# A change to a kernel

A Trainium2 kernel in raw Bass. Each change is traced through the code before it is run; then its result is given, and at the end why.

## The inputs

From the reference program:

~~~python
D_MODEL = 1024
BATCH = 1
SEQ = 128
DEPTH = 2
DEC_BATCH = 1
DEC_SEQ = 128
PAST_LEN = 128
F32 = jnp.float32
GRID_W = 64
HEAD_DIM = 64
HEADS_PER_GROUP = D_MODEL // (4 * HEAD_DIM)
MIX_WIDTH = 4 * HEADS_PER_GROUP * HEAD_DIM
WIN_HEADS = HEADS_PER_GROUP
WIN_KV_HEADS = WIN_HEADS // 2
WINDOW = 128
BLOCK = 128
DIFF_HEADS = HEADS_PER_GROUP
DIFF_HALF = HEAD_DIM // 2
MLA_HEADS = HEADS_PER_GROUP
MLA_Q_RANK = 3 * D_MODEL // 16
MLA_KV_RANK = D_MODEL // 8
MLA_NOPE = HEAD_DIM
MLA_ROPE = HEAD_DIM // 2
MLA_VDIM = HEAD_DIM
NA_HEADS = HEADS_PER_GROUP
NA_ROWS = 8
NA_COLS = 16
D_FF = ((8 * D_MODEL // 3 + 127) // 128) * 128
N_EXPERTS = 8
TOP_K = 2
D_FF_EXPERT = 7 * D_MODEL // 2
ROPE_THETA = 10000.0
EPS = 1e-6
NEG_INF = -1e30
DENSE_KEY_LIMIT = 2048
Q_BLOCK = 128
IN_WIDTH = sum(IN_SIZES)
kernel_name = 'hybrid_diffusion_parallel_heads_step'
~~~

The reference program's inputs, by name, type and shape:

~~~text
x_prompt: float32 [1, 128, 1024]
x_sample: float32 [1, 128, 1024]
cache_win_k: float32 [1, 2, 2, 128, 64]
cache_win_v: float32 [1, 2, 2, 128, 64]
cache_diff_k: float32 [1, 2, 4, 128, 64]
cache_diff_v: float32 [1, 2, 4, 128, 64]
cache_mla_ckv: float32 [1, 2, 128, 128]
cache_mla_kpe: float32 [1, 2, 128, 32]
cache_na_k: float32 [1, 2, 4, 128, 64]
cache_na_v: float32 [1, 2, 4, 128, 64]
c: float32 [1, 1024]
c_ctx: float32 [1024]
w_ada: float32 [2, 1024, 6144]
b_ada: float32 [2, 6144]
norm_mix_pre: float32 [2, 1024]
norm_mix_post: float32 [2, 1024]
norm_ffn_pre: float32 [2, 1024]
norm_ffn_post: float32 [2, 1024]
w_in: float32 [2, 1024, 2400]
w_o: float32 [2, 1024, 1024]
win_sink: float32 [2, 4]
diff_lq1: float32 [2, 32]
diff_lk1: float32 [2, 32]
diff_lq2: float32 [2, 32]
diff_lk2: float32 [2, 32]
diff_subln: float32 [2, 64]
mla_q_norm: float32 [2, 192]
mla_kv_norm: float32 [2, 128]
mla_wuq: float32 [2, 192, 384]
mla_wukv: float32 [2, 128, 512]
na_rpb: float32 [2, 4, 15, 31]
ffn_w_gate: float32 [1, 1024, 2816]
ffn_w_up: float32 [1, 1024, 2816]
ffn_w_down: float32 [1, 2816, 1024]
moe_router: float32 [1, 1024, 8]
moe_w_gate: float32 [1, 8, 1024, 3584]
moe_w_up: float32 [1, 8, 1024, 3584]
moe_w_down: float32 [1, 8, 3584, 1024]
~~~

## The kernel

This version passes the check below. Parts that the changes do not touch are left out, as marked.

~~~python
import math
from contextlib import ExitStack
import numpy as np
import concourse.bass as bass
from concourse import mybir
F32 = mybir.dt.float32
F32R = mybir.dt.float32r
I32 = mybir.dt.int32
ALU = mybir.AluOpType
ACT = mybir.ActivationFunctionType
AX = mybir.AxisListType.X
P = 128
# ... lines 13 to 32 left out
CAP = P
# ... lines 34 to 162 left out
def program(nc, ins, outs):
# ... lines 164 to 167 left out
    with ExitStack() as ctx:
# ... lines 169 to 254 left out
        ps = ctx.enter_context(nc.psum_tensor("ps", [P, 8, 512], F32))
# ... lines 256 to 295 left out
        m_col0, m_lhi, m_llo, m_idx, m_hrow, m_grow, m_rows, m_sum = (sem(n) for n in ("moe_last_cols0", "moe_last_y_hi", "moe_last_y_lo", "moe_idx", "moe_h_stored", "moe_rows_gathered", "moe_y_rows_written", "moe_sum_loaded"))
# ... lines 297 to 386 left out
        def _(sp):
            def slot_free(r):
# ... lines 389 to 391 left out
                if before is None:
                    sp.wait_ge(lo_done, r - NRAW - MOE_R + MOE_U + 1)
                elif before[0] == "ada":
                    sp.wait_ge(ada_used, ada_end(*before[1:]))
                else:
                    sp.wait_ge(lo_done, SPLIT.index(before) + 1)
            def fetch(slot, dst, src):
                sp.dma_start(dst, src).then_inc(raw_in[slot], 16)
            def rows4(r, src, rows0, cols, col0):
                slot_free(r)
                fetch(r % NRAW, raw[:, r % NRAW, 0:4 * cols].rearrange("p (k n) -> p k n", k=4),
                      src[rows0:rows0 + 512, col0:col0 + cols].rearrange("(k p) n -> p k n", p=P))
            def ffn_gu(slot, f, h):
                for i, w in enumerate((fwg, fwu)):
                    fetch(slot, raw[:, slot, :].rearrange("p (k n) -> p k n", k=4)[:, :, 256 * i:256 * i + 256],
                          w[0, 512 * h:512 * h + 512, 256 * f:256 * f + 256].rearrange("(k p) n -> p k n", p=P))
            def ffn_d(slot, f):
                fetch(slot, raw[:, slot, :].rearrange("p (t n) -> p t n", t=2),
                      fwd[0, bass.ds(256 * f, 256), :].rearrange("(t p) n -> p t n", p=P))
            def load(r):
                what, l, n = STREAM[r]
                if what == "ada":
                    rows4(r, w_ada[l], 512 * (n % 2), 512, 512 * (n // 2))
                elif what == "win":
                    rows4(r, w_in[l], 512 * (n % 2), WIN_N, WIN_N * (n // 2))
                elif what == "wo":
                    rows4(r, w_o[l], 512 * (n % 2), 512, 512 * (n // 2))
                else:
                    slot_free(r)
                    f, k = (n + 1) // 3, (n + 1) % 3
                    if n < 2:
                        ffn_gu(r % NRAW, 0, n)
                    elif n == 3 * NFF - 1:
                        ffn_d(r % NRAW, NFF - 1)
                    elif k < 2:
                        ffn_gu(r % NRAW, f, k)
                    else:
                        ffn_d(r % NRAW, f - 1)
            for r in range(MOE_R):
                load(r)
            def moe_gu(slot, w, e, j, h):
                fetch(slot, raw[:, slot, :].rearrange("p (k n) -> p k n", k=4),
                      w[0, bass.ds(e, 1), 512 * h:512 * h + 512, bass.ds(512 * j, 512)]
                      .rearrange("a (k p) n -> p (a k) n", p=P))
            def moe_d(slot, e, j, h):
                fetch(slot, raw[:, slot, :].rearrange("p (t n) -> p t n", t=2),
                      mwd[0, bass.ds(e, 1), bass.ds(512 * j + 256 * h, 256), :]
                      .rearrange("a (t p) n -> p (a t) n", p=P))
            def moe_pass(p):
                b = MOE_U + p * 42 * NE
                def free(t, c):
                    sp.wait_ge(lo_done, 6 * t + (c - NRAW + 1))
                def expert(e, first):
                    for k, w in ((0, mwg), (2, mwu)):
                        for h in range(2):
                            if first:
                                slot_free(raw_of(b + k + h))
                            else:
                                free(7 * e, b + k + h)
                            moe_gu(raw_of(b + k + h) % NRAW, w, e, 0, h)
                    def block(j, first):
                        for k, w in ((0, mwg), (2, mwu)):
                            for h in range(2):
                                c = b + 4 + k + h
                                if first:
                                    slot_free(raw_of(c))
                                else:
                                    free(7 * e + (j - 1), c)
                                moe_gu(raw_of(c) % NRAW, w, e, j, h)
                        for h in range(2):
                            c = b + 8 + h
                            if first:
                                slot_free(raw_of(c))
                            else:
                                free(7 * e + (j - 1), c)
                            moe_d(raw_of(c) % NRAW, e, j - 1, h)
                    if first:
                        block(1, True)
                    with sp.Fori(2 if first else 1, NJ) as j:
                        block(j, False)
                    for h in range(2):
                        free(7 * e, b + 40 + h)
                        moe_d(raw_of(b + 40 + h) % NRAW, e, NJ - 1, h)
                expert(0, True)
                with sp.Fori(1, NE) as e:
                    expert(e, False)
# ... lines 478 to 484 stand in the diff
                sp.dma_start(y[0], x[:, s, :]).then_inc(out_x, 16)
            sp.wait_ge(out_x, 32)
            for l in range(DEPTH):
                sp.wait_ge(out_ctx[l], NOUT)
        @block.gpsimd
        def _(pool):
            steps = [0]
            def link(i):
                steps[0] += 1
                i.then_inc(pool_step, 1)
                pool.wait_ge(pool_step, steps[0])
            pool.dma_start(rows_c[0:8, :], c_ctx.rearrange("(k n) -> k n", k=KT)).then_inc(in_c, 16)
            pool.dma_start(rows_c[8:16, :], c_lat[0].rearrange("(k n) -> k n", k=KT)).then_inc(in_c, 16)
            pool.dma_start(cst[:, 0:C_FIRST], consts[:, 0:C_FIRST]).then_inc(in_cst, 16)
            pool.dma_start(x[:, 0, :], x_prompt[0]).then_inc(in_x[0], 16)
            pool.dma_start(x[:, 1, :], x_sample[0]).then_inc(in_x[1], 16)
            for i, v in enumerate((n_mix_pre, n_mix_post, n_ffn_pre, n_ffn_post)):
                pool.dma_start(rows_g[16 * i:16 * i + 16, :], v.rearrange("l (k n) -> (l k) n", k=KT)).then_inc(in_g, 16)
            pool.dma_start(rows_b, b_ada.rearrange("l (k n) -> (l k) n", n=P)).then_inc(in_g, 16)
            def rstd(dst, ssq, eps, done):
                n = ssq.shape[-1]
                link(pool.tensor_scalar(ssq, ssq, eps, None, ALU.add))
                pool.tensor_tensor(dst, ssq, cst[:, C_NEGH:C_NEGH + 1].to_broadcast([P, n]), ALU.pow).then_inc(done, 1)
            def norm_rstd(l, which, s):
                q = 4 * l + 2 * which + s
                pool.wait_ge(nsq, q + 1)
                rstd(stat[:, 3 * q + 2:3 * q + 3], stat[:, 3 * q:3 * q + 1], D * EPS, nrs)
            def post_half(l, s):
                o = 24 + 3 * (4 * l + s)
                pool.wait_ge(psq, sq_count(l, 0, s, 0))
                link(pool.tensor_scalar(stat[:, 120 + o // 3:121 + o // 3], stat[:, o:o + 1], D * EPS, None, ALU.add))
            def post_rstd(l, which, s):
                q = 4 * l + 2 * which + s
                o = 24 + 3 * q
                pool.wait_ge(psq, sq_count(l, which, s, 1))
                if which:
                    rstd(stat[:, o + 2:o + 3], stat[:, o:o + 1], D * EPS, prs)
                else:
                    rstd(stat[:, o + 2:o + 3], stat[:, o + 1:o + 2], stat[:, 120 + o // 3:121 + o // 3], prs)
            def gate_store(n):
                pool.wait_ge(g_evac, n + 1)
                pool.dma_start(g_dram[n].rearrange("s t c -> t s c"), g_cols[:, :, :]).then_inc(g_out, 16)
                pool.wait_ge(g_out, 16 * (n + 1))
            def gate_load(n, s):
                if n % 2:
                    pool.wait_ge(nT, 4 * n + 2 * s + 2)
                else:
                    pool.wait_ge(oT, n + s + 1)
                pool.dma_start(xn[:, s, :], bass.AP(tensor=g_dram[n].tensor, offset=s * D, ap=[[0, P], [1, D]])).then_inc(g_in[s], 16)
            def layer_loads(l):
                q = in_layer[l]
                if l:
                    pool.wait_ge(o_evac, 10)
                else:
                    pool.wait_ge(hi_done, 3)
                    pool.dma_start(cst[:, C_FIRST:C_N], consts[:, C_FIRST:C_N]).then_inc(in_tables, 16)
                for dst, src in ((kcache[:, K_WK:K_WK + 128], cwk), (kcache[:, K_DK:K_DK + 256], cdk),
                                 (kcache[:, K_NK:K_NK + 256], cnk), (vcache[:, V_W:V_W + 128], cwv),
                                 (vcache[:, V_D:V_D + 256], cdv), (vcache[:, V_N:V_N + 256], cnv)):
                    pool.dma_start(dst.rearrange("p (h d) -> p h d", d=HD),
                                   src[0, l].rearrange("h t d -> t h d")).then_inc(q, 16)
                pool.dma_start(kcache[:, K_CKV:K_CKV + 128], cckv[0, l]).then_inc(q, 16)
                pool.dma_start(kcache[:, K_KPE:K_KPE + 32], ckpe[0, l]).then_inc(q, 16)
                for i in range(2):
                    src = wuq_d[l, 96 * i:96 * i + 96, :].rearrange("p (h d) -> p h d", h=4)
                    o = 384 * i
                    pool.dma_start(wuq[0:96, o:o + 256].rearrange("p (h d) -> p h d", h=4), src[:, :, 0:HD]).then_inc(q, 16)
                    pool.dma_start(wuq[0:96, o + 256:o + 384].rearrange("p (h d) -> p h d", h=4), src[:, :, HD:96]).then_inc(q, 16)
                src = wukv_d[l].rearrange("p (h d) -> p h d", h=4)
                pool.dma_start(wukv[:, 0:256].rearrange("p (h d) -> p h d", h=4), src[:, :, 0:HD]).then_inc(q, 16)
                pool.dma_start(wukv[:, 256:512].rearrange("p (h d) -> p h d", h=4), src[:, :, HD:P]).then_inc(q, 16)
                for o, n, v in ((R_SINK, 4, win_sink), (R_LAM, 32, lq1), (R_LAM + 32, 32, lk1), (R_LAM + 64, 32, lq2),
                                (R_LAM + 96, 32, lk2), (R_SUB, 64, subln), (R_QN, QR, q_norm), (R_KVN, P, kv_norm)):
                    pool.dma_start(par[:, o:o + n], bcast_row(v, l, n)).then_inc(q, 16)
                for qr in range(2):
                    for kr in range(2):
                        first = (l * 4 * RPB_R + kr - qr + 7) * RPB_C - (GRID_W - 1) + NA_COLS - 1
                        pool.dma_start(bm[64 * qr:64 * qr + 64, :].rearrange("p (h k) -> p h k", h=4)[:, :, 64 * kr:64 * kr + 64],
                                       bass.AP(tensor=rpb.tensor, offset=first,
                                               ap=[[1, 64], [RPB_R * RPB_C, 4], [1, 64]])).then_inc(q, 16)
# ... lines 565 to 654 left out
        def _(act):
# ... lines 656 to 873 left out
            def last_round():
                b = MOE_U + 42 * (NE - 1)
                act.wait_ge(m_rows, 48 + 16 * (NE - 1))
                for q in range(2):
# ... lines 878 to 881 left out
                    act.activation(y_hi[:, 512 * q:512 * q + 512], ps[:, 2 + q, :], ACT.Copy, scale=gates_e[:, NE - 1:NE]).then_inc(m_lhi, 1)
# ... lines 883 to 908 left out
                    norm_hi(1, 0, 0)
                    norm_scale(1, 0, 1)
                    norm_h(1, 0, 1)
                    norm_hi(1, 0, 1)
                    rows(1, 2)
                    act.wait_ge(out_ctx[0], NOUT)
                def c_sq(s):
                    act.wait_ge(win_evac[s], NWIN * l + NWIN - 1)
                    o, r = 192 * s, 48 + 6 * (2 * l + s)
                    act.activation(xn[:, 0, o:o + QR], proj[s][:, CQ:CQ + QR], ACT.Square, accum_out=stat[:, r:r + 1])
                    act.activation(otmp[:, 128 * s:128 * s + P], proj[s][:, CKV:CKV + P], ACT.Square,
                                   accum_out=stat[:, r + 1:r + 2]).then_inc(csq, 1)
                for j in range(NWIN):
                    split_to(min(win_u(l, j) + 3, win_u(l, NWIN)) if l else (6, 7, 8, 9, 10)[j])
                    if j == NWIN - 1:
                        c_sq(1)
                    act.wait_ge(win_mm0, NWIN * l + j + 1)
                    for dst, src in proj_copies(0, j):
                        last = act.activation(dst, src, ACT.Copy)
                    last.then_inc(win_evac[0], 1)
                    if j == NWIN - 2:
                        c_sq(0)
                        act.activation(kp4[0].rearrange("p (h d) -> p h d", h=4),
                                       proj[0][:, KPE:KPE + 32].unsqueeze(1).to_broadcast([P, 4, 32]), ACT.Copy).then_inc(kp4_ready[0], 1)
                    split_to(min(win_u(l, j) + 4, win_u(l, NWIN)) if l else (6, 7, 8, 10, 10)[j])
                split_to(wo_u(l, 0) + 1)
                for s, step in FIRST_BY[0]:
                    prep(l, s, step)
                exps(l, 0)
                act.wait_ge(lam_s, l + 1)
                act.activation(lam[:, 2:4], lam[:, 0:2], ACT.Exp).then_inc(lam_e, 1)
                rows(l, 2 + l)
                exps(l, 1)
                for i in range(10):
                    if i % 2:
                        probs_T_keys1(l, i)
                    if i < 8 and (i % 2, LATER[i // 2]) in LATER_BY[0]:
                        prep(l, i % 2, LATER[i // 2])
                    if i + 2 < 10:
                        exps(l, i + 2)
                    if l == 0 and i == 3:
                        rows(0, 3)
                    if i == 7:
                        split_to(wo_u(l, 0) + 3)
                gate_cols(l, 0, 6)
                if l == 0:
                    rows(0, 4)
                for s in range(2):
                    act.wait_ge(oT, 2 * l + s + 1)
                    act.activation(x_hi[:, s, :].rearrange("p (a b) -> p a b", a=2), o_T(s), ACT.Copy).then_inc(o_hi, 1)
                    if l and s == 0:
                        rows(1, 4)
                post_half(l, 0, 0)
                split_to(wo_u(l, 0) + 4)
                post_half(l, 1, 0)
                act.wait_ge(out_ctx[l], NOUT)
                if l == 0:
                    split_to(wo_u(l, 2) + 2)
                post_half(l, 0, 1)
                norm_sq(l, 1, 0)
                if l:
                    post_half(l, 1, 1)
                norm_scale(l, 1, 0)
                if l == 0:
                    post_half(l, 1, 1)
                if l:
                    norm_sq(l, 1, 1)
                norm_h(l, 1, 0)
                if l == 0:
                    norm_hi(l, 1, 0)
                    norm_sq(l, 1, 1)
                norm_scale(l, 1, 1)
                rows(l, 5)
                norm_h(l, 1, 1)
                if l == 0:
                    norm_hi(l, 1, 1)
                    rows(1, 1)
                    split_to(FFN_U + 3)
                    ffn()
            route()
# ... lines 989 to 995 stand in the diff
            last_round()
            for h in range(2):
                for s in range(2):
                    last_sq(h, s)
        @block.vector
        def _(dve):
            steps, split = [0], [0]
            def link(i):
                steps[0] += 1
                i.then_inc(dve_step, 1)
                dve.wait_ge(dve_step, steps[0])
            def lo(t, c):
                dve.wait_ge(hi_done, 6 * t + (c + 1))
                if prev_in_slot(c) is not None:
                    dve.wait_ge(used, 6 * t + prev_in_slot(c) + 1)
                n = slice(0, width(c))
                dve.tensor_sub(split_lo(c, n), raw[:, raw_of(c) % NRAW, n], split_hi(c, n)).then_inc(lo_done, 1)
            def split_to(end):
                for u in range(split[0], end):
                    lo(0, u)
                split[0] = max(split[0], end)
            def b2(v, n):
                return v.unsqueeze(2).to_broadcast([P, v.shape[1], n])
            dve.memset(h_hi[:, :].bitcast(F32), 0.0).then_inc(fill_ready, 1)
            link(dve.memset(cond[:, :, :, :], 0.0))
            dve.wait_ge(cond_T, 1)
            for i in range(2):
                last = dve.tensor_copy(cond[:, :, i, 2 * i:2 * i + 2], ps[:, 6, 0:16].rearrange("p (s k) -> p k s", s=2))
            last.then_inc(cond_ready, 1)
            def init_columns():
                dve.wait_ge(init_T, 1)
                dve.tensor_scalar(gcol[:, :, :, :], ps[:, 2, 0:64].rearrange("p (a l k) -> p a l k", a=4, l=DEPTH), math.sqrt(D), None, ALU.mult)
                dve.tensor_copy(bcol[:, :, :, :], ps[:, 2, 128:224].rearrange("p (l a k) -> p l a k", l=DEPTH, a=6)).then_inc(init_cols, 1)
                dve.wait_ge(init_cols, 1)
            sections = [0]
            def section(l, k):
                sections[0] += 1
                assert SECTIONS[sections[0] - 1] == (l, k)
                dve.wait_ge(col_T, sections[0])
                src = col_ps(l, k).rearrange("p (t i s) -> p i t s", i=2, s=2)
                def col(v):
                    return v.rearrange("p (i t) -> p i t", i=2).unsqueeze(3).to_broadcast([P, 2, 4, 2])
                def two(v):
                    return v.rearrange("p (i t) s -> p i t s", i=2)
                if l == 0 and k < 2:
                    n = slice(4 - 4 * k, 8 - 4 * k)
                    dve.tensor_tensor(mod[:, 0, 0, n, :], src[:, 1], b2(bcol[:, 0, 0, n], 2), ALU.add)
                    link(dve.tensor_tensor(mtmp[:, n, :], src[:, 0], b2(bcol[:, 0, 1, n], 2), ALU.add))
                    dve.scalar_tensor_tensor(out=mod[:, 0, 1, n, :], in0=mtmp[:, n, :], scalar=1.0, in1=b2(gcol[:, 0, 0, n], 2),
                                             op0=ALU.add, op1=ALU.mult).then_inc(mod_ready, 1)
                elif k % 3 == 0:
                    dve.tensor_tensor(two(mod[:, l, k, :, :]), src, col(bcol[:, l, k, :]), ALU.add).then_inc(mod_ready, 1)
                else:
                    link(dve.tensor_tensor(two(mtmp[:, :, :]), src, col(bcol[:, l, k, :]), ALU.add))
                    g = gcol[:, {1: 0, 2: 1, 4: 2, 5: 3}[k], l, :]
                    dve.scalar_tensor_tensor(out=mod[:, l, k, :, :], in0=mtmp[:, :, :], scalar=1.0 if k % 3 == 1 else 0.0,
                                             in1=b2(g, 2), op0=ALU.add, op1=ALU.mult).then_inc(mod_ready, 1)
                dve.wait_ge(mod_ready, sections[0])
            def norm_h(l, which, s):
                q = 4 * l + 2 * which + s
                h = h_of(l, which)[s]
                dve.wait_ge(nT, 2 * q + 1)
                for k in range(4):
                    last = dve.tensor_scalar(h[:, P * k:P * k + P], ps[:, T_bank(l, which, s), P * k:P * k + P],
                                             mod[:, l, 3 * which + 1, k, s:s + 1], mod[:, l, 3 * which, k, s:s + 1],
                                             ALU.mult, ALU.add)
                last.then_inc(nh[0], 1)
            def norm_lo(l, which, s, halves=(0, 1)):
                q = 4 * l + 2 * which + s
                for h in halves:
                    n = slice(512 * h, 512 * h + 512)
                    dve.wait_ge(nhi, half_count(q, h))
                    dve.tensor_sub(x_lo[:, s, n], h_of(l, which)[s][:, n], x_hi[:, s, n]).then_inc(nlo, 1)
            def rope(v, g, w):
                cc, sc = (C_COS64, C_SIN64) if w == 64 else (C_COS32, C_SIN32)
                n = g * w
                t1, t2 = xn[:, 1, 0:n], xn[:, 1, 512:512 + n]
                cos = cst[:, cc:cc + w].unsqueeze(1).to_broadcast([P, g, w])
                sin = cst[:, sc:sc + w].rearrange("p (a b m) -> p a b m", a=2, b=2)
                v4 = v.rearrange("p (g a b m) -> p g a b m", g=g, a=2, b=2)
# ... lines 1076 to 1225 left out
            def route():
# ... lines 1227 to 1252 left out
                dve.tensor_scalar(pos[:, 1, :, 0:NE], tmp, 1.0 + CAP, None, ALU.subtract)
# ... lines 1254 to 1360 left out
            def last_rest():
                for q in range(2):
                    dve.wait_ge(m_lhi, q + 1)
# ... lines 1364 to 1416 left out
                        link(rope(proj[1][:, KPE:KPE + 32], 1, 32))
                        dve.wait_ge(in_layer[l], N_LAYER)
                        dve.tensor_copy(kp4[2].rearrange("p (h d) -> p h d", h=4),
                                        kcache[:, K_KPE:K_KPE + 32].unsqueeze(1).to_broadcast([P, 4, 32])).then_inc(kp4_ready[1], 1)
                        dve.tensor_copy(kp4[1].rearrange("p (h d) -> p h d", h=4),
                                        proj[1][:, KPE:KPE + 32].unsqueeze(1).to_broadcast([P, 4, 32])).then_inc(roped, 1)
                        for s in range(2):
                            dve.wait_ge(crs, 2 * l + s + 1)
                            r = 48 + 6 * (2 * l + s)
                            for o, n, g, c in ((CQ, QR, R_QN, 4), (CKV, P, R_KVN, 5)):
                                v = proj[s][:, o:o + n]
                                last = dve.scalar_tensor_tensor(out=v, in0=v, scalar=stat[:, r + c:r + c + 1], in1=par[:, g:g + n],
                                                                op0=ALU.mult, op1=ALU.mult)
                            last.then_inc(cnorm, 1)
                        dve.wait_ge(cnorm, 2 * l + 2)
                for i in range(2):
                    o = R_LAM + 64 * i
                    last = dve.tensor_tensor_reduce(out=xn[:, 1, 512 + 32 * i:544 + 32 * i], in0=par[:, o:o + 32], in1=par[:, o + 32:o + 64],
                                                    scale=1.0, scalar=0.0, op0=ALU.mult, op1=ALU.add, accum_out=lam[:, i:i + 1])
                last.then_inc(lam_s, 1)
                for step in ("A", "B0", "B1", "D"):
                    prep(l, step)
                soft_pre(l, 0)
                soft_pre(l, 1)
                for step in ("BM", "C1"):
                    prep(l, step)
                dve.wait_ge(lam_e, l + 1)
                link(dve.scalar_tensor_tensor(out=lam[:, 4:5], in0=lam[:, 3:4], scalar=-lam_init, in1=lam[:, 2:3],
                                              op0=ALU.add, op1=ALU.subtract))
                link(dve.tensor_scalar(par[:, R_SUB:R_SUB + 64], par[:, R_SUB:R_SUB + 64], (1.0 - lam_init) * math.sqrt(HD), None, ALU.mult))
                for i in range(10):
                    soft_T(l, i)
                    if i + 1 < 10 and ITEMS[(i + 1) // 2] in ("B0", "B1"):
                        soft_diff(l, i + 1)
                    if i + 2 < 10:
                        soft_pre(l, i + 2)
                    if i in (1, 3):
                        prep(l, LATER[i // 2])
                    if i in ITEM_COLS[l]:
                        section(*ITEM_COLS[l][i])
                    if i == 9:
                        split_to(wo_u(l, 0) + 2)
                        out_lo(l, 0)
                    soft_out(l, i)
                    if i in (6, 7):
                        s = i - 6
                        n = 2 * l + s
                        dve.wait_ge(drs, n + 1)
                        o4 = xn[:, s, 256:512].rearrange("p (h d) -> p h d", h=4)
                        st = 80 + 12 * n
                        link(dve.tensor_tensor(o4, o4, b2(stat[:, st:st + 4], HD), ALU.mult))
                        dve.tensor_tensor(o4, o4, par[:, R_SUB:R_SUB + 64].unsqueeze(1).to_broadcast([P, 4, HD]),
                                          ALU.mult).then_inc(o_ready, 1)
                split_to(wo_u(l, 0) + 3)
                out_lo(l, 1)
                section(l, 4)
                gated(l, 0, 0, 0)
                split_to(wo_u(l, 0) + 4)
                gated(l, 0, 1, 0)
                if l == 0:
                    split_to(wo_u(l, 2) + 2)
                gated(l, 0, 0, 1)
                residual(l, 0, 0)
                gated(l, 0, 1, 1)
                if l:
                    residual(l, 0, 1)
                dve.wait_ge(out_ctx[l], NOUT)
                norm_h(l, 1, 0)
                if l == 0:
                    residual(l, 0, 1)
                    norm_lo(l, 1, 0)
                    split_to(wo_u(l, 2) + 2)
                norm_h(l, 1, 1)
                if l == 0:
                    norm_lo(l, 1, 1)
                    split_to(FFN_U + 3)
                    ffn()
            section(1, 5)
            split_to(MOE_U + 1)
            route()
# ... lines 1497 to 1503 stand in the diff
                dve.wait_ge(m_acc, 2 * NE + 2)
                dve.memset(ps[:, 2:6, :], 0.0).then_inc(ps_zero, 1)
                dve.wait_ge(ps_zero, 1)
            last_rest()
            dve.wait_ge(m_sum, 32)
            for h in range(2):
                for s in range(2):
                    dve.wait_ge(m_c, 2 * h + s + 1)
                    a = acc[s][:, 512 * h:512 * h + 512]
                    dve.tensor_add(a, a, ps[:, 4 - 2 * s + h, :]).then_inc(acc_ready, 1)
            for s in range(2):
                dve.wait_ge(g_in[s], 64)
                dve.wait_ge(acc_ready, 3 + s)
                last_ssq_of(s)
                link(dve.tensor_mul(xn[:, s, :], acc[s], xn[:, s, :]))
            for s in range(2):
                residual(1, 1, s)
        @block.tensor
        def _(pe):
            def products(t, c, tiles):
                pe.wait_ge(hi_done, 6 * t + (c + 1))
                for out, xh, xl, w, start, stop in tiles:
                    pe.matmul(out, xh, split_hi(c, w), start=start, stop=False, skip_group_check=True)
                    last = pe.matmul(out, xl, split_hi(c, w), start=False, stop=False, skip_group_check=True)
                last.then_inc(hi_used, 1)
                pe.wait_ge(lo_done, 6 * t + (c + 1))
                for out, xh, xl, w, start, stop in tiles:
                    last = pe.matmul(out, xh, split_lo(c, w), start=False, stop=stop, skip_group_check=True)
                last.then_inc(used, 1)
            def products_of(s, c, tiles):
                if s == 0:
                    pe.wait_ge(hi_done, c + 1)
                for out, xh, xl, w, start, stop in tiles:
                    pe.matmul(out, xh, split_hi(c, w), start=start, stop=False, skip_group_check=True)
                    last = pe.matmul(out, xl, split_hi(c, w), start=False, stop=False, skip_group_check=True)
                if s:
                    last.then_inc(hi_used, 1)
                else:
                    pe.wait_ge(lo_done, c + 1)
                for out, xh, xl, w, start, stop in tiles:
                    last = pe.matmul(out, xh, split_lo(c, w), start=False, stop=stop, skip_group_check=True)
                if s:
                    last.then_inc(used, 1)
                return last
            def xcols(s, k):
                return x_hi[:, s, P * k:P * k + P], x_lo[:, s, P * k:P * k + P]
            def fill(n):
                for _ in range(n):
                    pe.matmul(ps[:, 3, :], h_hi[:, 0:P], h_hi[:, :], start=True, stop=True, skip_group_check=True)
            pe.wait_ge(fill_ready, 1)
            fill(12)
            pe.wait_ge(in_cst, 16)
            pe.wait_ge(cond_silu, 1)
            pe.transpose(ps[:, 6, 0:16], rows_s, ident(16)).then_inc(cond_T, 1)
            def ada(l, n):
                at, i, first, last_of = section_of(l, n)
                r, h, m = AT["ada", l, n], n % 2, SECTIONS.index(at)
                if first:
                    same = [i for i in range(m) if row_bank(i) == row_bank(m)]
                    if same:
                        pe.wait_ge(row_evac, same[-1] + 1)
                    if row_bank(m) == 1:
                        pe.wait_ge(mod_ready, m)
                pe.wait_ge(raw_in[r % NRAW], landed(r))
                for kt in range(4):
                    last = pe.matmul(row_ps(m)[CG * kt:CG * kt + CG, :], cond[:, 4 * h + kt, i, :],
                                     raw[:, r % NRAW, 512 * kt:512 * kt + 512], start=first, stop=last_of)
                last.then_inc(ada_used, 1)
            def columns(l, k):
                m = SECTIONS.index((l, k))
                pe.wait_ge(row_evac, m + 1)
                if m:
                    pe.wait_ge(mod_ready, m)
                for kt in range(4):
                    last = pe.matmul(col_ps(l, k)[:, 4 * kt:4 * kt + 4], mrow[:, m % 2, P * kt:P * kt + P],
                                     cst[:, C_SEL:C_SEL + 4], start=True, stop=True)
                last.then_inc(col_T, 1)
            def cols(k, n):
                return slice(n * k, n * k + n)
            def norm_T(l, which, s, halves=(0, 1)):
                q = 4 * l + 2 * which + s
                for k in (4 * h + i for h in halves for i in range(4)):
                    if k % 4 == 0:
                        pe.wait_ge(nxn, 2 * q + k // 4 + 1)
                    last = pe.transpose(ps[:, T_bank(l, which, s) + k // 4, cols(k % 4, P)], xn[:, s, cols(k, P)], ident())
                    if k % 4 == 3:
# ... lines 1590 to 1884 left out
            def moe(p):
# ... lines 1886 to 1956 left out
                def combine_last():
                    pe.wait_ge(m_back, 1)
                    for h in range(2):
                        pe.wait_ge(m_lhi, h + 1)
# ... lines 1961 to 2008 left out
                        down_last(7 * e, b + 40, n0 + (NJ - 1))
                    else:
                        down(7 * e, b + 40, n0 + (NJ - 1), final=True)
                if p == 0:
                    pe.wait_ge(r_row, 2)
                else:
                    pe.wait_ge(m_acc, 2)
                gather(0)
                if p == 0:
                    pe.wait_ge(g_evac, 4)
                expert(0, True)
                with pe.Fori(1, NE if p else NE - 1) as e:
                    expert(e, False)
                if not p:
                    expert(NE - 1, False, last=True)
                    combine_last()
                else:
                    combine(NE - 1)
            for l in range(DEPTH):
                if l == 0:
                    pe.wait_ge(cond_ready, 1)
                    ada(0, 4)
                    fill(4)
                    ada(0, 5)
                    fill(4)
                    pe.wait_ge(in_g, 80)
                    pe.transpose(ps[:, 2, 0:64], rows_g, ident(64))
                    pe.transpose(ps[:, 2, 128:224], rows_b, ident(96)).then_inc(init_T, 1)
                    ada(0, 0)
                    fill(4)
                    ada(0, 1)
                    norm_T(0, 0, 0, (0,))
                    columns(0, 1)
                    norm_T(0, 0, 0, (1,))
                    norm_T(0, 0, 1)
                    fill(4)
                else:
                    for n in (2, 3, 8):
                        ada(1, n)
                    columns(1, 0)
                    ada(1, 9)
                    norm_T(1, 0, 0)
                    ada(1, 10)
                    ada(1, 11)
                def w_in_unit(j, h, s):
                    if j >= 3 and h == 0:
                        pe.wait_ge(win_evac[s], NWIN * l + j - 2)
                    if l and j == 2 and h == s == 0:
                        pe.wait_ge(row_evac, SECTIONS.index((1, 2)) + 1)
                    if j == 0:
                        norm_ready(l, 0, s, h)
                    if l == h == 0 and s and j in (1, 2):
                        pe.wait_ge(nkeep, j)
                    last = products_of(s, win_c(l, j, h), [(ps[:, 2 + 2 * (j % 3) + s, 0:WIN_N], *xcols(s, 4 * h + k), cols(k, WIN_N),
                                                            h == 0 and k == 0, h == 1 and k == 3) for k in range(4)])
                    if s == 0 and h:
                        last.then_inc(win_mm0, 1)
                if l == 0:
                    for j in range(3):
                        for s in range(2):
                            w_in_unit(j, 0, s)
                            for n in {(0, 1): (6, 7), (1, 0): (2, 3)}.get((j, s), ()):
                                ada(0, n)
                            if j == s == 1:
                                columns(0, 0)
                    for j in range(3):
                        for s in range(2):
                            w_in_unit(j, 1, s)
                for j in range(0 if l else 3, NWIN):
                    for s in range(2):
                        for h in range(2):
                            w_in_unit(j, h, s)
                            if l and j == s == h == 0:
                                norm_T(1, 0, 1)
                attention(l)
                out_projection(l)
                if l == 0:
                    dense()
                    pe.wait_ge(f_h, NFF)
            route()
# ... lines 2089 to 2095 stand in the diff
        "norm_ffn_pre", "norm_ffn_post", "w_in", "w_o", "win_sink", "diff_lq1", "diff_lk1", "diff_lq2", "diff_lk2",
        "diff_subln", "mla_q_norm", "mla_kv_norm", "mla_wuq", "mla_wukv", "na_rpb", "ffn_w_gate", "ffn_w_up",
        "ffn_w_down", "moe_router", "moe_w_gate", "moe_w_up", "moe_w_down"]
_OUTS = [(1, P, D), (1, P, D), (1, DEPTH, 2, P, HD), (1, DEPTH, 2, P, HD), (1, DEPTH, 4, P, HD), (1, DEPTH, 4, P, HD),
         (1, DEPTH, P, P), (1, DEPTH, P, 32), (1, DEPTH, 4, P, HD), (1, DEPTH, 4, P, HD)]
def kernel(**inputs):
    import concourse.bacc as _bacc
    from concourse.bass_utils import run_bass_kernel_spmd as _run
    nc = _bacc.Bacc("TRN2", target_bir_lowering=False, num_devices=1)
    arrays, ins, outs = {}, [], []
    for name in _INS + ["constants"]:
        a = constants() if name == "constants" else np.ascontiguousarray(inputs[name])
        arrays[f"in_{name}"] = a
        ins.append(nc.dram_tensor(f"in_{name}", a.shape, mybir.dt.from_np(a.dtype), kind="ExternalInput").ap())
    for i, shape in enumerate(_OUTS):
        outs.append(nc.dram_tensor(f"out_{i}", shape, F32, kind="ExternalOutput").ap())
    program(nc, ins, outs)
    r = _run(nc, [arrays], core_ids=[0])
    return tuple(r.results[0][f"out_{i}"] for i in range(len(_OUTS)))
~~~

## The check

Each version is built for the chip and then run in the instruction-level simulator with its race detector on. The run must end, and the outputs must be finite and agree with the reference within bounds. A version can fail by a data race, a semaphore race, a deadlock, NaN or inf, wrong values, a read of memory that it has not written, or a refusal by the build. The simulator fills memory that was never written with NaN and refuses most reads of bytes that still belong to an earlier tile. The race detector takes semaphore waits and drains, with what follows from them, as order. Queue order serves between TensorE's matmuls and transposes, except in the row-tile case below; on another engine it does not order a compute instruction's write after an earlier compute instruction's read, whatever the distance. It also counts as data races, when nothing orders them, two engines on one PSUM bank and 32-partition quadrant, reads included; two matmuls from different row tiles of one tiling mode into one bank and quadrant; and two Pool instructions in which different Q7 cores both read or both write the same 16 partitions, the cores being counted from each operand's start partition. A wait on an engine's compute instruction covers its earlier compute instructions. Most reads of SBUF or PSUM bytes last written under another tensor's name are refused, padding included.

## Change 1, to the kernel above

~~~diff
--- before.py
+++ after.py
@@ -478,7 +478,7 @@
             moe_pass(0)
             sp.wait_ge(r_ready, 1)
             n = sp.value_load(flag[0:1, 0:1], min_val=0, max_val=2 * P)
-            with sp.If(n > CAP):
+            with sp.If(n > 16):
                 moe_pass(1)
             for s, y in ((0, y_prompt), (1, y_sample)):
                 sp.wait_ge(x_upd, 7 + s)
@@ -989,7 +989,7 @@
             moe(0)
             act.wait_ge(r_ready, 1)
             n = act.value_load(flag[0:1, 0:1], min_val=0, max_val=2 * P)
-            with act.If(n > CAP):
+            with act.If(n > 16):
                 last_round()
                 moe(1)
                 act.wait_ge(ps_zero, 1)
@@ -1497,7 +1497,7 @@
             moe(0)
             dve.wait_ge(r_ready, 1)
             n = dve.value_load(flag[0:1, 0:1], min_val=0, max_val=2 * P)
-            with dve.If(n > CAP):
+            with dve.If(n > 16):
                 last_rest()
                 last_sum()
                 moe(1)
@@ -2089,7 +2089,7 @@
             moe(0)
             pe.wait_ge(r_ready, 1)
             n = pe.value_load(flag[0:1, 0:1], min_val=0, max_val=2 * P)
-            with pe.If(n > CAP):
+            with pe.If(n > 16):
                 moe(1)
 _INS = ["x_prompt", "x_sample", "cache_win_k", "cache_win_v", "cache_diff_k", "cache_diff_v", "cache_mla_ckv",
         "cache_mla_kpe", "cache_na_k", "cache_na_v", "c", "c_ctx", "w_ada", "b_ada", "norm_mix_pre", "norm_mix_post",
~~~

### Trace

1. The diff has four hunks, all on one condition.
 - Hunk 1, SP queue: `with sp.If(n > CAP)` becomes `n > 16`, guarding `moe_pass(1)`, the weight fetches into the `raw` slots.
 - Hunk 2, ScalarE: same condition, guarding `last_round()`, `moe(1)`, `act.wait_ge(ps_zero, 1)` and what follows.
 - Hunk 3, VectorE: same, guarding `last_rest()`, `last_sum()`, `moe(1)`, the wait `m_acc >= 2 * NE + 2` and the memset of `ps[:, 2:6, :]`.
 - Hunk 4, TensorE: same, guarding `moe(1)`.
 No buffer, bank, semaphore or shape is altered; `CAP = P` = 128 stays in use elsewhere.

2. What is n? Each engine reads `flag[0:1, 0:1]` after `wait_ge(r_ready, 1)`, with bounds 0 to 2 * P = 256. There are 2 streams of 128 rows, 256 tokens, `TOP_K = 2` and `N_EXPERTS = 8`. That is 512 assignments, 64 per expert on average. The bound 256 and the comparison with CAP fit n being the largest number of tokens any one expert receives; the lines that write `flag` are left out. If so, n is at least 512 / 8 = 64 by pigeonhole, so n > 16 holds for every input, while n > 128 needs a quite skewed router.

3. Do the engines agree on the branch? SP, ACT, DVE and PE all compare the same value with 16. The Pool queue is not in the diff. Does Pool hold a branch of its own on CAP? Its printed part ends in `layer_loads`, and lines 565 to 654 are left out. The semaphores `m_idx`, `m_rows` and `m_sum` belong to row gather and store work, and `act.wait_ge(m_rows, 48 + 16 * (NE - 1))` is a count in DMA units. Whether Pool or another queue issues those DMAs is not shown, nor whether that issue is conditional. All four printed `If(n > CAP)` sites are changed.

4. Is the second pass real work, not a stub? `moe_pass(p)` sets `b = MOE_U + p * 42 * NE`, so pass 1 continues the chunk count after pass 0's 42 * 8 = 336. In pass 1 `expert(0, True)` uses `slot_free(raw_of(c))`, and the Fori loops use `free(t, c)` on `lo_done`. PE's `moe(1)` waits `m_acc >= 2`, gathers, and runs `pe.Fori(1, NE if p else NE - 1)`, ending in `combine(NE - 1)`. So p = 1 is a full overflow pass, over ranks CAP and above.

5. What does pass 1 compute when no expert exceeds 128? `dve.tensor_scalar(pos[:, 1, :, 0:NE], tmp, 1.0 + CAP, None, ALU.subtract)` gives the second pass positions of rank minus CAP. With every rank below 128 these are negative and match no slot index. Could that yield wrong values or NaN? A one-hot selection that matches nothing gathers zero rows; SwiGLU of zero is zero and the combine adds zero. Weights are finite, so zero products stay finite. CAP in that line is not edited, so nothing between 17 and 128 is counted twice.

6. Is the last expert of pass 0 special? `expert(NE - 1, False, last=True)` and `combine_last()` run unconditionally on PE. Under the branch ACT does `last_round()` and DVE `last_rest()` and `last_sum()`, then `moe(1)`. After the branch ACT runs `last_round()` and DVE runs `last_rest()` again. Does the first execution spend semaphores that the second waits for?

7. Follow it. `last_round` waits `m_rows >= 48 + 16 * (NE - 1)` = 160 and increments `m_lhi` once per q: 2 after the first run. `combine_last` on PE is built for p == 0 only and waits `m_lhi >= h + 1`. After `moe(1)`, the diff context on ACT shows `act.wait_ge(ps_zero, 1)`, and further down `last_round()` again. DVE zeroes `ps[:, 2:6, :]` after `m_acc >= 2 * NE + 2` = 18, so the second round evacuates zeros from `ps[:, 2 + q, :]`. This path is deliberate: `ps_zero` exists only for it. The replay's waits are already met; its stores add zero to `y_hi`.

8. Can the replay race? On the taken path, the second `last_round` writes `y_hi` while `combine_last` has read it in the first; `act.wait_ge(ps_zero, 1)` follows `m_acc` 18, which stands after PE's pass 1. That orders the write after PE's read. ACT's PSUM read follows the memset through `ps_zero`.

9. Does the final sum still hold? `dve.wait_ge(m_c, 2 * h + s + 1)` is met by `combine_last` at h, s up to 4; then `tensor_add(a, a, ps[:, 4 - 2 * s + h, :])` reads banks 4, 5, 2, 3. With the branch taken these are exactly the memset banks 2 to 5, so zeros are added, `last_sum()` having added the real ones. No double count. `acc_ready` keeps rising, its waits being thresholds.

10. Weighing: the overflow branch is now always taken, and its printed lines are complete and consistent on all four engines. The riskiest access is the replayed `last_round` read of PSUM, closed by `act.wait_ge(ps_zero, 1)`. What remains is the unshown body of the branch, which the old condition may seldom have exercised. The forecast is a pass.

Verdict before the run: it passes the check (chance of passing: 66 in 100).

### Result

The version failed with a data race.

~~~text
PsumBankConflict: PSUM bank conflict (core 0): Activation READ(ps) and the earlier DVE READ(ps) both use PSUM bank 2, partitions 0-31, and nothing orders them: the earlier instruction is DVE instruction #1514 and engine Activation is only synchronized with DVE instructions through #1513.
Prior Instruction I-4466 : DVE TensorScalarPtr wait:S[moe_last_y_hi]>=1 out=[dt.float32r@y_lo_53_set:[[1024, 128], [1, 512]]] in=[dt.float32@ps_set+1024:[[4096, 128], [1, 512]], dt.float32@region_set+10287:[[11904, 128], [1, 1]], dt.float32r@y_hi_52_set:[[1024, 128], [1, 512]]] op0=AluOpType.mult reverse0=False op1=AluOpType.subtract reverse1=False apply_transpose=False is_tensor_scalar_addr=False is_scalar_tensor_tensor=True is_tensor_tensor_scan=False negate_second_output=False  update:S[moe_last_y_lo]++1
Current Instruction I-2653 : ACT Activation wait:S[moe_last_cols0]>=1 out=[dt.float32r@y_hi_52_set:[[1024, 128], [1, 512]]] in=[dt.float32@ps_set+1024:[[4096, 128], [1, 512]], 0, dt.float32@region_set+10287:[[11904, 128], [1, 1]], 0] func=ActivationFunctionType.Copy  update:S[moe_last_y_hi]++1
~~~

## Trying a fix

Activation's read of PSUM bank 2, which writes y_hi, has no order with DVE's read of it in `last_rest()`, instruction #1514; Activation is synchronized only through #1513, likely the end of the `ps_zero` handshake. With `n > 16` taken, both engines execute `last_round()` and `last_rest()` twice. The first round leaves `m_lhi` at 2, so in the replay `dve.wait_ge(m_lhi, q + 1)`, asking for 1 and 2, no longer waits for ACT. Both engines start from the memset and read banks 2 and 3 freely; y_hi is raced too, and the final `tensor_add` reads those banks as well. The four lowered conditions exposed this latent replay fault. DVE needs ACT's second pair of increments, 2 + 2 = 4, only on the taken path. One wait at the end of DVE's branch covers all these reads; raising the shared waits would hang the untaken path.

~~~diff
--- before.py
+++ after.py
@@ -1505,4 +1505,5 @@
                 dve.memset(ps[:, 2:6, :], 0.0).then_inc(ps_zero, 1)
                 dve.wait_ge(ps_zero, 1)
+                dve.wait_ge(m_lhi, 4)
             last_rest()
             dve.wait_ge(m_sum, 32)
~~~

ACT's replay needs `ps_zero`, which the memset has already signalled, and thresholds its first round already met, so it reaches `m_lhi` 4 without DVE and no deadlock arises. DVE's replay and final adds then follow both ACT reads and the y_hi writes. The open risk is the left-out `last_sum()` and `last_sq`: if the former also increments `acc_ready`, the tail's thresholds may be met too early, a second race. A pass is somewhat more likely. Chance of passing: 66 in 100.

The patched version passed the check.

The run confirms that DVE waiting for `m_lhi` 4 on the taken path removes the race without a deadlock; the patched version was not run on a chip. It cures the fault, keeps all four conditions, and gives up only the overlap of the replayed halves. The feared second race through `acc_ready` did not show. The try argued partly from left-out lines that ACT's other waits are met; that the run ended without a deadlock shows that they are.

## Why change 1 failed

The deciding rule is that a wait for at least a count, already met by an earlier round, orders nothing in a later one. The Trainium skill's PSUM page adds that two engines in one bank and quadrant collide, reads against reads included.

Before the change the branch was likely not taken: `m_lhi` started at 0, so the waits for 1 and 2 bound.

Overlapping on a chip, such reads raise `PSUM_COLLISION` and can return wrong data; that harm was not run.

The trace in hindsight. Step 6 asked the right question, whether the first execution spends semaphores the second waits for. Step 7 answered it with "The replay's waits are already met" and took that as harmless. Step 8 tested the replayed ACT accesses only against the memset and PE, and never against DVE's second `last_rest()`. The count was available: two calls of each function, against thresholds of only 1 and 2.

Step 7 is also wrong that the stores "add zero to `y_hi`": the `activation` overwrites it. Step 9 claims `last_sum()` and `m_c` facts that no printed line establishes. Its remark that `acc_ready` "keeps rising, its waits being thresholds" reassures with step 7's error: a count that rises before the replay can make a fixed threshold stale. Whether `last_sum()` raises it is not printed, and the run of the patched version showed no race there.

Step 10's "complete and consistent" therefore rested on an unchecked pair. Its claim that `act.wait_ge(ps_zero, 1)` closes the replayed PSUM read is false: it orders that read after the memset and not against DVE's next read. Step 1 is wrong that the ScalarE branch guards "what follows" `act.wait_ge(ps_zero, 1)`: that wait is the branch's last line, and the next `last_round()` stands outside it, as step 6 says.

To carry over. When a change makes a branch live whose code is executed again after it, recount every semaphore threshold for the second execution: a wait already met by the first does not order one engine after the other engine's second execution. Unless another wait or a drain, with what follows from them, orders them, conflicting accesses race, and that includes two engines that only read one PSUM bank and quadrant.
